# A change to a kernel

A Trainium2 kernel in raw Bass. Each change is traced through the code before it is run; then its result is given, and at the end why.

## The inputs

From the reference program:

~~~python
D_MODEL = 1024
BATCH = 1
SEQ = 2048
DEPTH = 1
CHUNK = 64
ROPE_THETA = 10000.0
EPS = 1e-6
NEG_INF = -1e30
ATT_HEAD_DIM = 64
ATT_WIDTH = D_MODEL // 2
ATT_HEADS = ATT_WIDTH // ATT_HEAD_DIM
ATT_KV_HEADS = ATT_HEADS // 4
ATT_GROUP = ATT_HEADS // ATT_KV_HEADS
KV_WIDTH = ATT_KV_HEADS * ATT_HEAD_DIM
WINDOW = 128
WINDOW_CHUNKS = WINDOW // CHUNK
WIN_KEYS = WINDOW_CHUNKS * CHUNK
HGRN_WIDTH = D_MODEL - ATT_WIDTH
HGRN_EXPAND = 128
HGRN_HEADS = HGRN_WIDTH // HGRN_EXPAND
HGRN_HEAD_K = HGRN_EXPAND
HGRN_HEAD_V = HGRN_WIDTH // HGRN_HEADS
D_MIX = ATT_WIDTH + HGRN_WIDTH
_IN_SIZES = (ATT_WIDTH, KV_WIDTH, KV_WIDTH, ATT_WIDTH,
             HGRN_WIDTH, HGRN_WIDTH, HGRN_WIDTH, HGRN_WIDTH)
P_IN = int(sum(_IN_SIZES))
SPLIT_POINTS = tuple(int(v) for v in np.cumsum(_IN_SIZES)[:-1])
kernel_name = "hybrid_swa_sink_hgrn2_block"
_drawn_inputs = setup_inputs
def setup_inputs(seed: int = 0) -> dict:
    key = jax.random.key(seed)
    ks = jax.random.split(key, 8)
    x = jax.random.normal(ks[0], (BATCH, SEQ, D_MODEL), jnp.float32)
    w_norm_pre = 1.0 + 0.01 * jax.random.normal(ks[1], (DEPTH, D_MODEL), jnp.float32)
    w_in = jax.random.normal(ks[2], (DEPTH, D_MODEL, P_IN), jnp.float32) * D_MODEL ** -0.5
    attn_sinks = 0.5 * jax.random.normal(ks[3], (DEPTH, ATT_HEADS), jnp.float32)
    hgrn_lb = 0.1 * jax.random.normal(ks[4], (DEPTH + 1, HGRN_WIDTH), jnp.float32)
    hgrn_norm = 1.0 + 0.01 * jax.random.normal(ks[5], (DEPTH, HGRN_HEAD_V), jnp.float32)
    w_out = jax.random.normal(ks[6], (DEPTH, D_MIX, D_MODEL), jnp.float32) * D_MIX ** -0.5
    w_norm_post = 1.0 + 0.01 * jax.random.normal(ks[7], (DEPTH, D_MODEL), jnp.float32)
    return {"x": x, "w_norm_pre": w_norm_pre, "w_in": w_in, "attn_sinks": attn_sinks,
            "hgrn_lb": hgrn_lb, "hgrn_norm": hgrn_norm, "w_out": w_out,
            "w_norm_post": w_norm_post}
def setup_inputs(seed=0):
    import zlib
    import numpy as np
    out = dict(_drawn_inputs(seed))
    spreads = {}
    factors = {'w_norm_pre': 3.397, 'attn_sinks': 64.0, 'hgrn_norm': 37.797, 'w_norm_post': 46.243}
    for name, (base, spread) in spreads.items():
        noise = np.random.default_rng([zlib.crc32(name.encode()), seed]).standard_normal(out[name].shape)
        drawn = base * np.exp(spread * noise) if base else spread * noise
        out[name] = __import__('jax').numpy.asarray(drawn.astype(out[name].dtype))
    for name, factor in factors.items():
        out[name] = (out[name] * factor).astype(out[name].dtype)
    return out
~~~

## The kernel

This version passes the check below. Parts that the changes do not touch are left out, as marked.

~~~python
import math
from contextlib import ExitStack
import numpy as np
import concourse.bass as bass
from concourse import mybir
FP32 = mybir.dt.float32
FP32R = mybir.dt.float32r
INT32 = mybir.dt.int32
ALU = mybir.AluOpType
ACT = mybir.ActivationFunctionType
AX = mybir.AxisListType
P = 128
SEQ, D_MODEL = 2048, 1024
N = 512
TILES = SEQ // N
KT = D_MODEL // P
CHUNK = 64
CHUNKS = N // CHUNK
PAIRS = N // P
HEADS = 4
QT = 4
# ... lines 22 to 27 left out
H0 = Z0 + QT
OUT0 = H0 + 4 * HEADS
WT = OUT0 + KT
# ... lines 31 to 55 stand in the diff
    return FAST_ROWS[w - OUT0] if t >= FAST and w >= OUT0 else w
SCORES0 = Z0 + 2
PAIR0 = H0 + 3
XSQ = [s for s in range(PAIR0 + 3, OUT0) if (s - 1 - H0) % 4 != 0][:KT]
MIXA = {SCORES0 + CHUNKS + 4: (0, 1), SCORES0 + CHUNKS + 5: (2, 3)}
H_PARTS = {OUT0 + 1: (0, 1, 2), OUT0 + 2: (3, 4, 5), OUT0 + 3: (6, 7)}
# ... lines 62 to 72 stand in the diff
    return H0 + 4 * h + 1
def value(h):
    return H0 + 4 * h + 2
def gate(h):
    return H0 + 4 * h + 3
def out_step(h):
    return gate(h) + (4 if h < HEADS - 1 else 2)
def before(i):
    return next((j for j in range(i - 1, -1, -1) if SPLIT_SLOT[j] == SPLIT_SLOT[i]), None)
def split_at(s):
    return [w for w in (s + 2, s + 3) if w - s == (2 if w % WT in (0, 1, 2, 31, 32, 33) else 3)]
def splits(t, s):
    return [t * WT + w for w in split_at(s) if 2 < t * WT + w < FRESH]
LATE = 6
FRESH = WT + LATE
DVE_LOW = range(3, FRESH)
FIRST_SPLIT = 2
ENTRY = [(w, k - lag, part) for first, last in ((0, 4), (4, 6), (6, 8)) for w in (K_TILE, V_TILE)
         for k in range(first, last + 1) for lag, part in ((0, 0), (1, 1), (1, 2)) if first <= k - lag < last]
Y_POOL = (0, 2)
P_STEP = SCORES0 + 2 * PAIRS - 1
# ... lines 94 to 106 stand in the diff
        def sb(name, shape, dt=FP32):
            return ctx.enter_context(nc.sbuf_tensor(name, [P] + shape, dt))
        def sem(name):
            return ctx.enter_context(nc.semaphore(name))
        raw_at = (nc.sbuf_base + 31) // 32 * 32
        sb("raw_area", [6, KT, P])
        w_raw = nc.alloc_sbuf_tensor_at("w_raw", [P, RAW_SLOTS, KT, P], FP32, offset=raw_at)
        s_hi, s_lo = (nc.alloc_sbuf_tensor_at(n, [P, 3, QT, 2 * P], FP32R, offset=raw_at + i * 12 * QT * 2 * P)
                      for i, n in enumerate(("s_hi", "s_lo")))
# ... lines 116 to 118 left out
        w_hi, w_lo = (sb(n, [max(SPLIT_SLOT) + 1, KT, P], FP32R) for n in ("w_hi", "w_lo"))
# ... lines 120 to 163 left out
        a11, a21 = q_gate[:, QT:, 0:2 * P], q_gate[:, QT:, 2 * P:]
        s3 = q_gate[:, 0:2, :].rearrange("p q (k n) -> p (q k) n", k=2)
# ... lines 166 to 169 left out
        t_hi = [mix[:, 2 * i:2 * i + 2, :] for mix in (mix_hi, mix_lo) for i in range(2)]
# ... lines 171 to 173 left out
        bank = [ctx.enter_context(nc.psum_tensor(f"bank{i}", [P, N], FP32)) for i in range(4)]
        head_b = bank[3]
        score_b, turn_b = (ctx.enter_context(nc.psum_tensor(n, [P, 2, N], FP32)) for n in ("score_b", "turn_b"))
# ... lines 177 to 180 left out
        x_bank, w_bank = (score_b[:, 0, :], turn_b[:, 0, :]), (bank[2], bank[1])
# ... lines 182 to 187 left out
        w_saved = [sem(f"w_saved{i}") for i in range(max(SPLIT_SLOT) + 1)]
        w_ready = [sem(f"w_ready{i}") for i in range(max(SPLIT_SLOT) + 1)]
        res_loaded = sem("res_loaded")
        stored = [sem(f"stored{i}") for i in range(2)]
        def count(name, per_tile):
            return Count(sem(name), per_tile)
        tile_done = Count(sem("tile_done"), FAST_WT, WT - 2)
        half_done = Count(sem("half_done"), 3, 0)
        x_summed, y_done, values_turned = count("x_summed", 1), count("y_done", 8), count("values_turned", 1)
        scored, turned, weighed = (count(n, PAIRS) for n in ("scored", "turned", "weighed"))
        kv_turned, a_done, u_done = (count(n, HEADS) for n in ("kv_turned", "a_done", "u_done"))
        o_done, o_summed = count("o_done", HEADS), count("o_summed", HEADS)
        hi_split, swapped = count("hi_split", WT), count("swapped", len(ROPE_TILES))
        gate_ln, gate_sig = (count(n, QT + HEADS) for n in ("gate_ln", "gate_sig"))
        f_ln, f_sig, f_log, f_exp = (count(n, HEADS) for n in ("f_ln", "f_sig", "f_log", "f_exp"))
        p_exp, p_turned, v_win_ready = count("p_exp", PAIRS), count("p_turned", PAIRS), count("v_win_ready", 1)
        kv_ready, o_squared, o_rstd = (count(n, HEADS) for n in ("kv_ready", "o_squared", "o_rstd"))
        mixa_hi, mixh_hi = count("mixa_hi", QT), count("mixh_hi", HEADS)
        x_squared, h_hi_done = count("x_squared", KT), count("h_hi_done", KT)
        y_squared, x_rstd, y_rstd = count("y_squared", 8), count("x_rstd", 1), count("y_rstd", 4)
        act_step = count("act_step", 2 * (QT + HEADS) + 2 * HEADS + HEADS + 1 + 4)
        tile_read = count("tile_read", OUT0)
        roped = count("roped", len(ROPE_TILES))
        gate_arg = count("gate_arg", QT + HEADS)
        f_gate, f_scan = count("f_gate", HEADS), count("f_scan", HEADS)
        a_masked, state_done, carried, o_gated, head_mixed = (count(n, HEADS) for n in ("a_masked", "state_done", "carried", "o_gated", "head_mixed"))
        m_sub, gated = (count(n, PAIRS) for n in ("m_sub", "gated"))
# ... lines 215 to 221 stand in the diff
        s_made, s_high, s_low = (Count(sem(n), HEADS, 0) for n in ("s_made", "s_high", "s_low"))
        a_sum, y_kept, y_took, y_posted = (Count(sem(n), i, 0) for n, i in (("a_sum", 1), ("y_kept", 6), ("y_took", 8), ("y_posted", 8)))
        t_raw, t_sum, t_high, t_low, t_saved = (sem(n) for n in ("t_raw", "t_sum", "t_high", "t_low", "t_saved"))
        lo_split = count("lo_split", WT)
        k_mid_done, o_low = count("k_mid_done", HEADS), count("o_low", HEADS)
# ... lines 227 to 233 stand in the diff
        pool_setup = sem("pool_setup")
        def loaded(sems, uses, tile, i, n=1):
            return (sems, tile * (16 * n * uses) + 16 * n * (i + 1))
        def wait_raw(engine, i):
            engine.wait_ge(w_loaded[i % RAW_SLOTS], 16 * (i // RAW_SLOTS + 1))
        def uses(slot, start, end):
            return SPLIT_SLOT[start:end].count(slot)
        def wait_saved(engine, i):
            slot = SPLIT_SLOT[i]
            engine.wait_ge(w_saved[slot], 32 * uses(slot, LATE, min(i, FRESH)))
        def wait_slot(engine, i):
            if before(i) is None:
# ... lines 246 to 249 left out
            elif v in (OUT0 + 3, WT - 1):
                engine.wait_ge(y_done.sem, y_done.after(tile, 3 if v == OUT0 + 3 else 7))
            else:
                engine.wait_ge(tile_done.sem, tile_done.after(tile, v - (v > OUT0 + 3)))
# ... lines 254 to 275 left out
        def _(sp):
            def load_x(tile, k):
                if k == 0:
                    sp.wait_ge(h_lo_done.sem, h_lo_done.after(tile - 1, -1))
                    sp.wait_ge(x_squared.sem, x_squared.after(tile - 1, -1))
                    sp.wait_ge(finished.sem, finished.after(tile - 2, -1))
                    sp.wait_ge(finished_pool.sem, finished_pool.after(tile - 2, -1))
# ... lines 283 to 290 left out
            def save_split(i):
                w, slot = i % WT, SPLIT_SLOT[i]
                sp.wait_ge(lo_split.sem, lo_split.after(0, 0) + i)
                for part, rows in ((w_hi, kept[0]), (w_lo, kept[1])):
                    sp.dma_start(rows[w * P:(w + 1) * P, :].rearrange("p (k m) -> p k m", k=KT),
                                 part[:, slot, :, :].bitcast(FP32)).then_inc(w_saved[slot], 16)
            def load_split(tile, w):
                slot, row = SPLIT_SLOT[index(tile, w)], rows_of(tile, w)
                wait_slot(sp, index(tile, w))
                wait_saved(sp, index(tile, w))
                if w == P7A and tile == FAST:
                    sp.wait_ge(t_saved, 16 * 2 * T_TILES)
# ... lines 303 to 305 left out
            def load_sums(j):
                if j == 0:
                    sp.wait_ge(lo_split.sem, lo_split.after(0, 0) + FRESH - 1)
                else:
                    sp.wait_ge(t_saved, 16 * T_TILES)
                for r, w in enumerate((B11, B21, B12, B22)):
                    sp.dma_start(w_raw[:, r, :, :], weights[(w + j) * P:(w + j + 1) * P, :].rearrange("p (k m) -> p k m", k=KT)).then_inc(t_raw, 16)
            def save_sums(j):
                sp.wait_ge(t_high, 4 * (j + 1))
                sp.wait_ge(t_low, 4 * (j + 1))
                for r, w in enumerate((T1, T4, T3, T2)):
                    rows = slice((w + j) * P, (w + j + 1) * P)
                    sp.dma_start(kept[0][rows, :].rearrange("p (k m) -> p k m", k=2), t_hi[r].bitcast(FP32)).then_inc(t_saved, 16)
                    sp.dma_start(kept[1][rows, :].rearrange("p (k m) -> p k m", k=KT), w_raw[:, r, :, :]).then_inc(t_saved, 16)
# ... lines 320 to 323 left out
            def load_residual(t, half):
# ... lines 325 to 327 left out
                else:
                    sp.wait_ge(h_lo_done.sem, h_lo_done.after(t, -1))
                    sp.wait_ge(x_squared.sem, x_squared.after(t, -1))
                    sp.wait_ge(finished.sem, finished.after(t - 1, -1))
                    sp.wait_ge(finished_pool.sem, finished_pool.after(t - 1, -1))
# ... lines 333 to 350 left out
            for t in range(TILES):
                for w in range(tiles_of(t)):
                    i = index(t, w)
# ... lines 354 to 360 left out
                        load_tables(0)
                    if w - H0 in range(0, KT, 2) and t + 1 < TILES:
# ... lines 363 to 375 stand in the diff
                if pool_pieces:
                    sp.wait_ge(finished_pool.sem, finished_pool.after(TILES - 1, pool_pieces - 1))
                sp.dma_start(out[bass.ds((TILES - 1) * N + b * P, P), cols[0] * N:(cols[-1] + 1) * N].rearrange("p (h n) -> p h n", n=N),
                              q_gate[:, 2 * b + cols[0]:2 * b + cols[-1] + 1, :]).then_inc(stored[b // 2], 16)
            sp.wait_ge(stored[0], 32 * TILES + 48)
            sp.wait_ge(stored[1], 48 * TILES + 32)
        @block.tensor
        def _(pe):
            for c in (tile_done, half_done, x_summed, y_done, values_turned, scored, turned, weighed, kv_turned, a_done, u_done, o_done, o_summed):
                c.start(pe)
            def sum_x(tile):
                if tile <= FAST:
                    pe.wait_ge(y_read.sem, y_read.after(tile, -4))
                else:
                    pe.wait_ge(y_posted.sem, y_posted.after(tile, -1))
# ... lines 391 to 398 left out
            def products(t, w, m, last):
                k, part = m // 3, m % 3
# ... lines 401 to 415 left out
            def scores(t, q):
                if q == 0:
                    pe.wait_ge(roped.sem, roped.after(t, QT))
                    if t <= FAST:
                        pe.wait_ge(y_read.sem, y_read.after(t, -1))
                    else:
                        pe.wait_ge(y_posted.sem, y_posted.after(t, -2))
# ... lines 423 to 436 left out
            def turn(t, q):
                pe.wait_ge(gated.sem, gated.after(t, q - 1))
# ... lines 439 to 446 left out
            def weigh(t, q):
                pe.wait_ge(p_turned.sem, p_turned.after(t, q))
                if q == PAIRS - 1 and t >= DVE_TURN:
                    pe.wait_ge(gated.sem, gated.after(t, q - 1))
# ... lines 451 to 456 left out
            def turn_values(t):
                pe.wait_ge(tile_read.sem, tile_read.after(t, V_TILE))
                pe.wait_ge(y_read.sem, y_read.after(t, -2))
# ... lines 460 to 462 left out
            def turn_head(t, h):
                pe.wait_ge(m_sub.sem, m_sub.after(t, PAIRS - 1 if gate(h) >= SCORES0 + CHUNKS else (gate(h) - SCORES0) // 2))
# ... lines 465 to 541 left out
            def out_plain(t):
# ... lines 543 to 547 left out
                for i, (k, b) in enumerate(order):
                    for part in range(3):
                        between(t, OUT0 + (3 * i + part) // step, (3 * i + part) % step)
                        if part == 0 and i % 8 == 0:
                            wait_split(pe, t, OUT0 + i // 8)
                        if part == 0 and k == 0 and b:
                            pe.wait_ge(tile_read.sem, tile_read.after(t, OUT0 - 4 + b))
# ... lines 555 to 563 left out
                for w in range(4):
                    wait_split(pe, t, OUT0 + 4 + w)
# ... lines 566 to 571 left out
            def unit_waits(t, n, w, k, i):
# ... lines 573 to 576 left out
                if (w, k, i) == (P7A, 0, 0):
                    pe.wait_ge(mixa_lo.sem, mixa_lo.after(t, QT - 1))
                    pe.wait_ge(tile_read.sem, tile_read.after(t, OUT0 - 3))
                if (w, k, i) == (P7A, 0, 1):
                    pe.wait_ge(tile_read.sem, tile_read.after(t, OUT0 - 1))
# ... lines 582 to 635 left out
            for t in range(TILES):
                if t == 0:
                    for w, k, part in ENTRY:
                        if k == 0 and part == 0:
                            pe.wait_ge(y_read.sem, y_read.after(0, (2, 3)[w] - 8))
# ... lines 641 to 655 left out
                for w in range(0 if t else V_TILE + 1, OUT0):
                    wait_split(pe, t, w)
                    if w < 4 and t <= FAST:
                        pe.wait_ge(y_read.sem, y_read.after(t, (2, 3, 1, 7)[w] - 8))
# ... lines 660 to 673 left out
        def _(act):
# ... lines 675 to 685 left out
            def split_hi(i):
# ... lines 687 to 689 left out
                act.activation(w_hi[:, SPLIT_SLOT[i], :, :], w_raw[:, i % RAW_SLOTS, :, :], ACT.Copy).then_inc(hi_split.sem, 1)
# ... lines 691 to 723 left out
            def square_x(tile, k):
# ... lines 725 to 727 left out
                dst = x_acc if k == 0 else x_sq
                act.activation(dst[:, :], x_in[:, k, :], ACT.Square).then_inc(x_squared.sem, 1)
            def round_h(tile, k):
                act.activation(h_hi[:, k, :], x_in[:, k, :], ACT.Copy, scale=w_pre[:, k:k + 1]).then_inc(h_hi_done.sem, 1)
            def square_y(t, half, b):
                i = 4 * half + b
                act.wait_ge(y_done.sem, y_done.after(t, i))
                act.wait_ge(y_squared.sem, y_squared.after(t, i - 1))
                act.activation(f_c[:, :], y_bank[half][b][:, :], ACT.Square, accum_out=y_sq[:, i:i + 1]).then_inc(y_squared.sem, 1)
            def keep(t, i, src, dst):
                act.activation(dst, src, ACT.Copy).then_inc(y_kept.sem, 1)
            def square_fast(t, i, src, column):
                act.wait_ge(y_squared.sem, y_squared.after(t, i - 1))
                act.activation(f_c[:, :], src, ACT.Square, accum_out=y_sq[:, column:column + 1]).then_inc(y_squared.sem, 1)
            def scale_of(t, i, b):
                if i == 0:
                    act.wait_ge(y_biased.sem, y_biased.after(t, 0))
                act.wait_ge(y_squared.sem, y_squared.after(t, 4 + i))
                rstd(t, y_sq[:, 4 + b:5 + b], y_scale[:, b:b + 1], D_MODEL, y_bias[:, b:b + 1]).then_inc(y_rstd.sem, 1)
            def sums_high(k):
                act.wait_ge(t_sum, k + 1)
                if k == 4:
                    act.wait_ge(t_saved, 16 * T_TILES)
                r = (0, 2, 3, 1)[k % 4]
                act.activation(t_hi[r], w_raw[:, r, :, :].rearrange("p k m -> p (k m)").rearrange("p (k n) -> p k n", k=2), ACT.Copy).then_inc(t_high, 1)
            act.wait_ge(vec_loaded, 16)
            act.wait_ge(x_head, 16)
            def first_hi(w, half):
                k = slice(half * KT // 2, (half + 1) * KT // 2)
                act.wait_ge(w_half[w] if half == 0 else w_loaded[w], 16)
                act.activation(w_hi[:, w, k, :], w_raw[:, w, k, :], ACT.Copy).then_inc(hi_half[w] if half == 0 else hi_split.sem, 1)
# ... lines 759 to 775 left out
            for t in range(TILES):
                links[0] = 0
                for s in range(WT):
# ... lines 779 to 789 left out
                    if s - 1 in ROPE_TILES:
                        r = ROPE_TILES.index(s - 1)
                        dst = (f_b, f_d)[r % 2]
# ... lines 793 to 795 left out
                        if r == 0 and t > FAST:
                            act.wait_ge(y_posted.sem, y_posted.after(t, -1))
# ... lines 798 to 824 left out
                    if z is not None:
# ... lines 826 to 833 left out
                    for head in range(HEADS):
                        if s == out_step(head) + 2:
                            act.wait_ge(head_mixed.sem, head_mixed.after(t, head))
                            act.activation(mix_hi[:, QT + head, :], h_mix[:, :], ACT.Copy).then_inc(mixh_hi.sem, 1)
                        if t >= FAST and s == out_step(head) + (3 if head < HEADS - 1 else 2):
                            act.wait_ge(s_made.sem, s_made.after(t, head))
# ... lines 840 to 849 stand in the diff
                        exp_scores(t, q)
                    if kind == 0:
                        act.wait_ge(f_gate.sem, f_gate.after(t, h))
# ... lines 853 to 855 left out
                    if t >= FAST and s == out_step(HEADS - 1):
                        act.wait_ge(tile_done.sem, tile_done.after(t, P1B))
                        for i in range(2):
                            keep(t, i, x_bank[i], p1[i])
                    for head in range(HEADS):
                        if s == out_step(head):
# ... lines 862 to 868 left out
                        if s == out_step(head) + 1:
# ... lines 870 to 891 left out
                    if t >= FAST and s in MIXA:
                        first = MIXA[s][0] == 0
                        act.wait_ge(gated.sem, gated.after(t, PAIRS - 1)) if first else act.wait_ge(a_sum.sem, a_sum.after(t, 0))
                        if t == FAST and first:
                            act.wait_ge(t_saved, 16 * 2 * T_TILES)
                        act.activation(mix_hi[:, 0:QT, 0:2 * P] if first else mix_hi[:, 0:QT, 2 * P:], a11 if first else s3,
# ... lines 898 to 903 stand in the diff
                    if s == OUT0 + 4 and t < FAST:
                        for b in range(4):
                            square_y(t, 0, b)
                if t < FAST:
                    for b in range(4):
                        square_y(t, 1, b)
                        if b == 0:
                            act.wait_ge(y_biased.sem, y_biased.after(t, 0))
                        act.wait_ge(y_squared.sem, y_squared.after(t, 4 + b))
                        rstd(t, y_sq[:, 4 + b:5 + b], y_scale[:, b:b + 1], D_MODEL, y_bias[:, b:b + 1]).then_inc(y_rstd.sem, 1)
                else:
                    act.wait_ge(half_done.sem, half_done.after(t, 0))
                    keep(t, 2, x_bank[0], u2[0])
                    act.wait_ge(tile_done.sem, tile_done.after(t, P6B))
                    keep(t, 3, x_bank[1], u2[1])
# ... lines 919 to 935 left out
                    act.wait_ge(tile_done.sem, tile_done.after(t, P3B))
                    square_fast(t, 7, x_bank[1], 5)
                    scale_of(t, 3, 1)
                if t + 1 < TILES:
# ... lines 940 to 943 left out
                    for b, cols, pieces, pool_pieces in STORES if t >= FAST else PLAIN_STORES:
                        act.wait_ge(finished.sem, finished.after(t, pieces - 1))
                        if pool_pieces:
                            act.wait_ge(finished_pool.sem, finished_pool.after(t, pool_pieces - 1))
# ... lines 948 to 951 left out
        def _(dve):
# ... lines 953 to 961 left out
            def low_h(tile, k):
                dve.wait_ge(h_hi_done.sem, h_hi_done.after(tile, k))
                dve.scalar_tensor_tensor(h_lo[:, k, :], x_in[:, k, :], w_pre[:, k:k + 1], h_hi[:, k, :],
                                         ALU.mult, ALU.subtract).then_inc(h_lo_done.sem, 1)
            def split_lo(i):
# ... lines 967 to 970 left out
                dve.tensor_tensor(w_lo[:, s, :, :], w_raw[:, i % RAW_SLOTS, :, :], w_hi[:, s, :, :], ALU.subtract).then_inc(lo_split.sem, 1)
# ... lines 972 to 976 left out
            def first_lo(w, half):
                k = slice(half * KT // 2, (half + 1) * KT // 2)
                dve.wait_ge(*((hi_half[w], 1) if half == 0 else (hi_split.sem, hi_split.after(0, w))))
                dve.tensor_tensor(w_lo[:, w, k, :], w_raw[:, w, k, :], w_hi[:, w, k, :],
                                  ALU.subtract).then_inc(lo_half[w] if half == 0 else lo_split.sem, 1)
# ... lines 982 to 991 left out
            dve.tensor_tensor(w_lo[:, 2, :, :], w_raw[:, 2, :, :], w_hi[:, 2, :, :], ALU.subtract).then_inc(lo_split.sem, 1)
# ... lines 993 to 995 left out
            dve.tensor_tensor(lb_e[:, HEADS:], lb_in[:, HEADS:], lb_m[:, :], ALU.subtract).then_inc(dve_setup, 1)
# ... lines 997 to 1002 left out
            dve.tensor_tensor(x_acc[:, :], q_gate[:, 0, :], q_gate[:, 1, :], ALU.add).then_inc(x_added.sem, x_added.per_tile)
# ... lines 1004 to 1039 left out
            def gate_first(t, i):
                dve.wait_ge(gate_ln.sem, gate_ln.after(t, i))
                dve.scalar_tensor_tensor(g_a[:, :], g_b[:, :], 0.0, g_a[:, :], ALU.min, ALU.subtract).then_inc(gate_arg.sem, 1)
            def gate_second(t, i, dst):
                dve.wait_ge(gate_sig.sem, gate_sig.after(t, i))
                if i < QT:
                    dve.tensor_tensor(dst, g_b[:, :], g_a[:, :], ALU.mult).then_inc(gate_done.sem, 1)
                else:
                    dve.scalar_tensor_tensor(dst, g_b[:, :], w_head, g_a[:, :], ALU.mult, ALU.mult).then_inc(gate_done.sem, 1)
# ... lines 1049 to 1089 left out
            def softmax_first(t, q):
# ... lines 1091 to 1104 left out
                if t == 0 and q == 0:
                    for c, keys in ((0, slice(0, CHUNK)), (1, slice(0, P))):
                        last = dve.tensor_tensor(by_chunk(probs[:, :, :])[:, :, c, :, keys], by_chunk(src)[:, :, c, :, keys],
                                                 by_chunk(wide(s_max[:, :]))[:, :, c, :, keys], ALU.subtract)
                else:
                    last = dve.tensor_tensor(probs[:, :, :], src, wide(s_max[:, :]), ALU.subtract)
# ... lines 1111 to 1121 left out
            def copy_y(t, half, b):
                dve.wait_ge(y_squared.sem, y_squared.after(t, 4 * half + b))
                dve.tensor_tensor(q_gate[:, 2 * b + half, :], y_bank[half][b][:, :], w_post_t[:, half, :], ALU.mult).then_inc(y_read.sem, 1)
            def sum_head(t, h):
                dve.wait_ge(head_mixed.sem, head_mixed.after(t, h))
                dve.wait_ge(s_low.sem, s_low.after(t, h - 1))
                dve.tensor_tensor(s_tmp[:, S2, :], h_mix[:, 2 * P:], s3[:, h, :], ALU.subtract).then_inc(s_step, 1)
# ... lines 1129 to 1134 stand in the diff
                dve.tensor_tensor(q_gate[:, 2 * b + half, :], src, w_post_t[:, half, :], ALU.mult).then_inc(y_posted.sem, 1)
# ... lines 1136 to 1141 stand in the diff
                for i in range(2):
                    took(t, i, p1[i], p1[i], y_pair[i][:, :])
                dve.wait_ge(mixa_lo.sem, mixa_lo.after(t, QT - 1))
                dve.wait_ge(s_low.sem, s_low.after(t, HEADS - 1))
                for i in range(2):
                    dve.wait_ge(y_took.sem, y_took.after(t, i))
                    post(t, i, p1[i], i, 0)
# ... lines 1149 to 1151 left out
                dve.wait_ge(tile_done.sem, tile_done.after(t, P4B))
# ... lines 1153 to 1155 left out
                for i in range(2):
                    dve.wait_ge(y_took.sem, y_took.after(t, 4 + i))
                    post(t, 2 + i, u2[i], 2 + i, 0)
                dve.wait_ge(y_squared.sem, y_squared.after(t, 3))
                dve.tensor_scalar(y_bias[:, :], y_sq[:, 0:4], 1.0 / D_MODEL, EPS, ALU.mult, ALU.add).then_inc(y_biased.sem, 1)
                for i in range(2):
                    dve.wait_ge(y_kept.sem, y_kept.after(t, 4 + i))
                    took(t, 6 + i, u4[i], u4[i], w_bank[i][:, :])
# ... lines 1164 to 1187 stand in the diff
            for t in range(TILES):
                links[0] = 0
                for s in range(WT):
                    q, odd = divmod(s - SCORES0, 2)
                    h_of, kind = divmod(s - 1 - H0, 4) if H0 < s <= OUT0 else (0, None)
                    if kind == 3:
                        mask_head(t, h_of)
                    if s - 2 in ROPE_TILES:
                        rope_turn(t, ROPE_TILES.index(s - 2))
# ... lines 1197 to 1211 left out
                            dve.transpose(g_a[:, :], v_t[:, :]).then_inc(values_flipped, 1)
                    for h in range(HEADS):
                        if s == out_step(h) + 1:
# ... lines 1215 to 1221 stand in the diff
                                dve.tensor_tensor(mix_lo[:, KT - 1, :], h_mix[:, :], mix_hi[:, KT - 1, :], ALU.subtract).then_inc(mixh_lo.sem, 1)
                            if h == HEADS - 1 and t >= FAST:
                                dve.wait_ge(s_high.sem, s_high.after(t, h))
                                dve.tensor_tensor(s_lo[:, :, h, :], s_tmp, s_hi[:, :, h, :], ALU.subtract).then_inc(s_low.sem, 1)
# ... lines 1226 to 1241 left out
                    for k in H_PARTS.get(s, ()) if t + 1 < TILES else ():
# ... lines 1243 to 1249 left out
                    if kind == 0:
                        dve.wait_ge(f_ln.sem, f_ln.after(t, h_of))
                        dve.scalar_tensor_tensor(f_a[:, :], f_b[:, :], 0.0, f_a[:, :], ALU.min, ALU.subtract).then_inc(f_arg.sem, 1)
                    if s == SCORES0 + 2 * PAIRS + 2:
                        q = PAIRS
                    if odd and 1 <= q < PAIRS or s == SCORES0 + 2 * PAIRS + 2:
                        gates = q_gate[:, QT:, pair(q - 1)].rearrange("p j (c n) -> p j c n", c=2)
                        dve.wait_ge(weighed.sem, weighed.after(t, q - 1))
                        if q == 1:
# ... lines 1259 to 1267 stand in the diff
                    if kind == 1:
                        dve.wait_ge(f_exp.sem, f_exp.after(t, h_of))
                        dve.wait_ge(a_done.sem, a_done.after(t, h_of - 1))
# ... lines 1271 to 1290 left out
                    if s == SCORES0 + 2 * PAIRS + 2:
                        dve.tensor_copy(k_t[:, 0, PAIRS, :], k_t[:, 1, PAIRS - 1, :])
                        dve.tensor_copy(v_win[64:128, 0, :], v_win[64:128, CHUNKS - 1, :])
                    if kind == 0:
                        dve.wait_ge(f_log.sem, f_log.after(t, h_of))
                        then(t, dve.tensor_tensor_scan(f_c[:, :], reset[:, :], f_b[:, :], 0.0, ALU.mult, ALU.add))
                        then(t, dve.tensor_copy(g_mid[:, :], by_pair(f_c[:, :])[:, :, CHUNK - 1]))
                        dve.tensor_tensor(by_pair(f_c[:, :]), by_pair(f_c[:, :]), g_mid[:, :].unsqueeze(2).broadcast_to([P, PAIRS, P]),
# ... lines 1299 to 1304 stand in the diff
                    if s == OUT0 + 4 and t < FAST:
                        for b in range(4):
                            copy_y(t, 0, b)
                        dve.tensor_scalar(y_bias[:, :], y_sq[:, 0:4], 1.0 / D_MODEL, EPS, ALU.mult, ALU.add).then_inc(y_biased.sem, 1)
                if t >= FAST:
                    out_fast(t)
                    continue
                for b in range(4):
                    if b == 3 and t + 1 < TILES:
                        dve.wait_ge(x_high, t + 1)
                        dve.tensor_tensor(mix_lo[:, 0, :], x_acc[:, :], mix_hi[:, 0, :], ALU.subtract).then_inc(x_low, 1)
# ... lines 1316 to 1318 left out
                    dve.wait_ge(y_rstd.sem, y_rstd.after(t, b))
                    dve.wait_ge(y_read.sem, y_read.after(t, 4 + b))
                    for half in range(b in Y_POOL, 2):
                        finish_y(t, b, half)
            assert links[0] == dve_step.per_tile - HEADS, links[0]
        @block.gpsimd
        def _(pool):
            for c in (lo_split, o_low, mixa_lo, mixh_lo, x_added,
                      y_scaled, finished_pool, s_low):
                c.start(pool)
            def split_lo(i):
# ... lines 1330 to 1332 left out
                s = SPLIT_SLOT[i]
                pool.tensor_tensor(w_lo[:, s, :, :], w_raw[:, i % RAW_SLOTS, :, :], w_hi[:, s, :, :], ALU.subtract).then_inc(lo_split.sem, 1)
            def add_x(tile, k):
# ... lines 1336 to 1353 stand in the diff
            pool.memset(a_t[:, :], 0.0)
            pool.memset(probs[:, :, :].rearrange("p (g c h) m -> p g c h m", g=2, c=2)[:, :, 0, :, CHUNK:], NEG_INF).then_inc(pool_setup, 1)
            pool.wait_ge(lo_split.sem, lo_split.after(0, 2))
            for t in range(TILES):
                for s in range(WT):
                    q, odd = divmod(s - SCORES0, 2)
                    h_of, kind = divmod(s - 1 - H0, 4) if H0 < s <= OUT0 else (0, None)
                    for h in range(HEADS):
                        if s == out_step(h) + 1:
                            pool.wait_ge(o_squared.sem, o_squared.after(t, h))
# ... lines 1364 to 1371 stand in the diff
                        pool.wait_ge(mixa_hi.sem, mixa_hi.after(t, 1 if first else QT - 1))
                        pool.tensor_tensor(mix_lo[:, 0:QT, cols], a11 if first else s3, mix_hi[:, 0:QT, cols], ALU.subtract).then_inc(mixa_lo.sem, 2)
                    for j in MIXA.get(s - 1, ()) if t < FAST else ():
                        pool.wait_ge(mixa_hi.sem, mixa_hi.after(t, j))
                        pool.tensor_tensor(mix_lo[:, j, :], q_gate[:, QT + j, :], mix_hi[:, j, :], ALU.subtract).then_inc(mixa_lo.sem, 1)
                    for h in range(HEADS):
                        if s == out_step(h) + 3 and h < HEADS - 1:
                            pool.wait_ge(mixh_hi.sem, mixh_hi.after(t, h))
                            pool.tensor_tensor(mix_lo[:, QT + h, :], h_mix[:, :], mix_hi[:, QT + h, :],
                                               ALU.subtract).then_inc(mixh_lo.sem, 1)
                        if t >= FAST and s == out_step(h) + 4 and h < HEADS - 1:
                            pool.wait_ge(s_high.sem, s_high.after(t, h))
                            pool.tensor_tensor(s_lo[:, :, h, :], s_tmp, s_hi[:, :, h, :], ALU.subtract).then_inc(s_low.sem, 1)
# ... lines 1385 to 1400 stand in the diff
    starts = np.cumsum([0, 512, 128, 128, 512, 512, 512, 512])
    q_a, k_a, v_a, z_a, q_r, f_r, i_r, z_r = (int(v) for v in starts)
# ... lines 1403 to 1407 left out
    columns = np.concatenate(columns, axis=1).reshape(KT, P, OUT0, P).transpose(2, 1, 0, 3)
    rows = [w_out[head(0, j + QT * g)] for j in range(QT) for g in range(2)] + [w_out[512:]]
    rows = np.concatenate(rows, axis=0).reshape(4, 2, P, 2, N).transpose(3, 0, 2, 1, 4)
    return np.concatenate([columns.reshape(OUT0 * P, KT * P), rows.reshape(KT * P, KT * P)], axis=0)
def rope_tables():
# ... lines 1413 to 1417 left out
    tiled = lambda a: np.ascontiguousarray(a.reshape(P, TILES, N).transpose(1, 0, 2).reshape(TILES * P, N), dtype=np.float32)
# ... lines 1419 to 1445 left out
~~~

## The check

Each version is built for the chip and then run in the instruction-level simulator with its race detector on. The run must end, and the outputs must be finite and agree with the reference within bounds. A version can fail by a data race, a semaphore race, a deadlock, NaN or inf, wrong values, a read of memory that it has not written, or a refusal by the build. The simulator fills memory that was never written with NaN and refuses most reads of bytes that still belong to an earlier tile.

## Change 1, to the kernel above

~~~diff
--- before.py
+++ after.py
@@ -31,25 +31,26 @@
 ROPE_TILES = [K_TILE] + [Q0 + j for j in range(QT)]
 RAW_SLOTS = 4
 SPLIT_SLOT = [s for r in (4, 4, 4, 4, 4, 4, 4, 3, 3) for s in range(r)]
-FAST = 1
+FAST = 2
 T_TILES = 8
 B11, B21, B12, B22 = OUT0, OUT0 + 2, OUT0 + 4, OUT0 + 6
 T1, T3, T2, T4 = WT, WT + 2, WT + 4, WT + 6
 P1A, P1B, P7A, P7B, P2A, P6A, P4A, P2B, P6B, P4B, P5A, P5B, P3A, P3B = range(OUT0, OUT0 + 14)
 FAST_ROWS = [B11, B11 + 1, T3, T3 + 1, B21, T2, T4, B21 + 1, T2 + 1, T4 + 1, T1, T1 + 1, B22, B22 + 1]
 FAST_WT = OUT0 + len(FAST_ROWS)
-SPLIT_SLOT = SPLIT_SLOT + [w % 4 for w in range(FAST_WT)] * (TILES - FAST)
-assert WT == 34 and OUT0 == 26 and FAST_WT % 4 == 0 and FAST == 1
+SPLIT_SLOT = SPLIT_SLOT * FAST + [w % 4 for w in range(FAST_WT)] * (TILES - FAST)
+assert WT == 34 and OUT0 == 26 and FAST_WT % 4 == 0 and FAST == 2
 UNITS = [(w, k, i) for w, ks in ((P1A, (0, 1)), (P1B, (2, 3)), (P7A, (0, 1)), (P7B, (2, 3)), (P2A, (0, 1)), (P6A, (0, 1)), (P4A, (0, 1)))
          for k in ks for i in range(2)]
-UNITS += [(w, k, i) for k in (2, 3) for w in (P2B, P6B, P4B) for i in range(2)]
+UNITS += [(w, k, i) for w in (P2B, P6B, P4B) for k in (2, 3) for i in range(2)]
 UNITS += [(P5A, k, i) for k in (0, 1) for i in range(2)] + [(P5B, k, i) for i in range(2) for k in (2, 3)]
 UNITS += [(w, k, i) for i in range(2) for w, ks in ((P3A, (0, 1)), (P3B, (2, 3))) for k in ks]
 S1, S2, S4 = range(3)
 def index(t, w):
-    return w if t == 0 else WT + (t - FAST) * FAST_WT + w
+    return t * WT + w if t < FAST else FAST * WT + (t - FAST) * FAST_WT + w
 def where(i):
-    return (0, i) if i < WT else (FAST + (i - WT) // FAST_WT, (i - WT) % FAST_WT)
+    t, w = divmod(i, WT)
+    return (t, w) if t < FAST else (FAST + (i - FAST * WT) // FAST_WT, (i - FAST * WT) % FAST_WT)
 def tiles_of(t):
     return WT if t < FAST else FAST_WT
 def rows_of(t, w):
@@ -62,11 +63,12 @@
 XSUM = 2
 V_TURN = SCORES0
 V_PLACE = tuple(range(V_TILE + 1, V_TILE + 5))
-STORES = ((2, (0, 1), 1, 1), (3, (0,), 2, 0), (3, (1,), 3, 0), (0, (0, 1), 4, 2), (1, (0, 1), 6, 0))
-LAST_STORES = STORES[:-1] + ((1, (0,), 5, 0), (1, (1,), 6, 0))
+STORES = ((2, (0, 1), 2, 0), (3, (0,), 3, 0), (3, (1,), 4, 0), (0, (0, 1), 6, 0), (1, (0, 1), 8, 0))
+LAST_STORES = STORES[:-1] + ((1, (0,), 7, 0), (1, (1,), 8, 0))
 PLAIN_STORES = ((0, (0, 1), 1, 1), (1, (0, 1), 3, 0), (2, (0, 1), 4, 2), (3, (0,), 5, 0), (3, (1,), 6, 0))
-SUMS_IN, SUMS_OUT = (6, 13), (11, 18)
-SUMS_AT = (5, 11)
+SUMS_IN, SUMS_OUT = 6, 12
+SUMS_AT = 5
+RES_AT = ((WT - 3, WT - 1),) * FAST + ((P3B, P3B),) * (TILES - FAST - 1) + ((H0, H0 + 1),)
 def forget(h):
     return H0 + 4 * h
 def query(h):
@@ -94,13 +96,14 @@
 DVE_TURN = 1
 FILL = {1: 1, 2: 2}
 class Count:
-    def __init__(self, sem, per_tile, first=None):
-        self.sem, self.per_tile, self.first = sem, per_tile, per_tile if first is None else first
+    def __init__(self, sem, per_tile, early=None):
+        early = per_tile if early is None else early
+        self.sem, self.sizes, self.per_tile = sem, [early] * FAST + [per_tile] * (TILES - FAST), max(early, per_tile)
     def start(self, engine):
         engine.sem_inc(self.sem, self.per_tile)
     def after(self, tile, i):
-        assert -(self.first or self.per_tile if tile == 1 else self.per_tile) <= i < (self.per_tile if tile else self.first)
-        return self.per_tile + (self.first + (tile - 1) * self.per_tile if tile else 0) + i + 1
+        assert -self.per_tile <= i < self.sizes[tile]
+        return self.per_tile + sum(self.sizes[:tile]) + i + 1
 def hybrid_block(nc, x, x_rows, weights, cos, sin, vectors, w_post, squares, out, kept):
     ctx = ExitStack()
     with ctx:
@@ -215,7 +218,7 @@
         h_lo_done = count("h_lo_done", KT)
         gate_done = count("gate_done", QT + HEADS)
         f_arg, f_d_scaled = count("f_arg", HEADS), count("f_d_scaled", HEADS)
-        y_read, y_biased, finished = count("y_read", 8), count("y_biased", 1), count("finished", 8 - len(Y_POOL))
+        y_read, y_biased, finished = count("y_read", 8), count("y_biased", 1), Count(sem("finished"), 8, 8 - len(Y_POOL))
         dve_step = count("dve_step", 1 + len(ROPE_TILES) + PAIRS * 5 + HEADS * 8)
         dve_setup, lb_step, s_step = sem("dve_setup"), sem("lb_step"), sem("s_step")
         act_setup, sum_step, vec_loaded = sem("act_setup"), sem("sum_step"), sem("vec_loaded")
@@ -227,7 +230,7 @@
         p_normed = count("p_normed", PAIRS)
         mixa_lo, mixh_lo = count("mixa_lo", QT), count("mixh_lo", HEADS)
         x_added = count("x_added", KT - 1)
-        y_scaled, finished_pool = count("y_scaled", 2), count("finished_pool", 2)
+        y_scaled, finished_pool = count("y_scaled", 2), Count(sem("finished_pool"), 0, 2)
         k_blocks, v_blocks = sem("k_blocks"), sem("v_blocks")
         x_high, x_low = sem("x_high"), sem("x_low")
         values_flipped, v_rows = sem("values_flipped"), sem("v_rows")
@@ -363,13 +366,13 @@
                         load_x(t + 1, w - H0)
                     if w == OUT0 and t + 1 < TILES:
                         load_tables(t + 1)
-                    if t == FAST and w in SUMS_IN:
-                        load_sums(SUMS_IN.index(w))
-                    if t == FAST and w in SUMS_OUT:
-                        save_sums(SUMS_OUT.index(w))
-                    if w == (P3A if t >= FAST else WT - 3):
+                    if FAST - 1 <= t <= FAST and w == SUMS_IN:
+                        load_sums(t - FAST + 1)
+                    if FAST - 1 <= t <= FAST and w == SUMS_OUT:
+                        save_sums(t - FAST + 1)
+                    if w == RES_AT[t][0]:
                         load_residual(t, 0)
-                    if w == tiles_of(t) - 1:
+                    if w == RES_AT[t][1]:
                         load_residual(t, 1)
             for b, cols, pieces, pool_pieces in LAST_STORES:
                 sp.wait_ge(finished.sem, finished.after(TILES - 1, pieces - 1))
@@ -840,10 +843,9 @@
                             if t == FAST and head == 0:
                                 act.wait_ge(t_saved, 16 * 2 * T_TILES)
                             act.activation(s_hi[:, :, head, :], s_tmp, ACT.Copy).then_inc(s_high.sem, 1)
-                    if t == FAST:
-                        for j, first in enumerate(SUMS_AT):
-                            for k in (0, 1) if s == first + 2 else (2, 3) if s == first + 3 else ():
-                                sums_high(4 * j + k)
+                    if FAST - 1 <= t <= FAST and s in (SUMS_AT + 1, SUMS_AT + 2):
+                        for k in range(2):
+                            sums_high(4 * (t - FAST + 1) + 2 * (s - SUMS_AT - 1) + k)
                     for i in splits(t, s) if s > K_TILE + 1 or s + t == 0 else ():
                         split_hi(i)
                     if not odd and 0 <= q < PAIRS:
@@ -898,6 +900,8 @@
                                        ACT.Copy).then_inc(mixa_hi.sem, 2)
                     for j in MIXA.get(s, ()) if t < FAST else ():
                         act.wait_ge(gated.sem, gated.after(t, PAIRS - 1))
+                        if t == FAST - 1 and j == 0:
+                            act.wait_ge(t_saved, 16 * T_TILES)
                         act.activation(mix_hi[:, j, :], q_gate[:, QT + j, :], ACT.Copy).then_inc(mixa_hi.sem, 1)
                     if s in XSQ and t + 1 < TILES:
                         square_x(t + 1, XSQ.index(s))
@@ -1129,6 +1133,19 @@
                 dve.tensor_tensor(s_tmp[:, S1, :], h_mix[:, 2 * P:], a21[:, h, :], ALU.add)
                 dve.wait_ge(s_step, (t - FAST) * HEADS + h + 1)
                 dve.tensor_tensor(s_tmp[:, S4, :], h_mix[:, 0:2 * P], s_tmp[:, S2, :], ALU.subtract).then_inc(s_made.sem, 1)
+            def sum_weights(j, part):
+                raw = lambda r: w_raw[:, r, :, :]
+                if part < 2:
+                    dve.wait_ge(t_raw, 64 * (j + 1))
+                    for k, dst, a, b in ((0, 0, 2, 0), (1, 2, 3, 2)) if part == 0 else ((2, 3, 3, 0), (3, 1, 1, 3)):
+                        if k:
+                            dve.wait_ge(t_sum, 4 * j + k)
+                        dve.tensor_tensor(raw(dst), raw(a), raw(b), ALU.subtract).then_inc(t_sum, 1)
+                else:
+                    dve.wait_ge(t_sum, 4 * j + 4)
+                    for k, r in ((0, 0), (1, 2)) if part == 2 else ((2, 3), (3, 1)):
+                        dve.wait_ge(t_high, 4 * j + k + 1)
+                        dve.tensor_tensor(raw(r), raw(r), t_hi[r].rearrange("p k n -> p (k n)").rearrange("p (k m) -> p k m", m=P), ALU.subtract).then_inc(t_low, 1)
             def took(t, i, dst, a, b):
                 dve.tensor_tensor(dst, a, b, ALU.add).then_inc(y_took.sem, 1)
             def post(t, i, src, b, half):
@@ -1136,6 +1153,9 @@
             def finish_y(t, b, half):
                 y = q_gate[:, 2 * b + half, :]
                 dve.scalar_tensor_tensor(y, y, y_scale[:, b:b + 1], x_in[:, 2 * b + half, :], ALU.mult, ALU.add).then_inc(finished.sem, 1)
+            def post_last(t, i):
+                dve.wait_ge(y_squared.sem, y_squared.after(t, 6 + i))
+                post(t, 6 + i, x_bank[i], i, 1)
             def out_fast(t):
                 dve.wait_ge(tile_done.sem, tile_done.after(t, P2B))
                 dve.wait_ge(y_kept.sem, y_kept.after(t, 1))
@@ -1164,24 +1184,16 @@
                 for i in range(2):
                     dve.wait_ge(y_took.sem, y_took.after(t, 6 + i))
                     post(t, 4 + i, u4[i], 2 + i, 1)
+                for i in range(2) if t + 1 < TILES else ():
+                    post_last(t, i)
                 dve.wait_ge(res_loaded, t * 32 + 32)
-                dve.wait_ge(y_posted.sem, y_posted.after(t, 5))
-                dve.wait_ge(y_rstd.sem, y_rstd.after(t, 0))
-                finish_y(t, 2, 1)
-                dve.wait_ge(y_rstd.sem, y_rstd.after(t, 1))
-                finish_y(t, 3, 0)
-                finish_y(t, 3, 1)
-                dve.wait_ge(y_squared.sem, y_squared.after(t, 6))
-                post(t, 6, x_bank[0], 0, 1)
-                dve.wait_ge(y_rstd.sem, y_rstd.after(t, 2))
-                dve.wait_ge(y_posted.sem, y_posted.after(t, 6))
-                finish_y(t, 0, 1)
-                dve.wait_ge(y_squared.sem, y_squared.after(t, 7))
-                post(t, 7, x_bank[1], 1, 1)
-                dve.wait_ge(y_rstd.sem, y_rstd.after(t, 3))
-                finish_y(t, 1, 0)
-                dve.wait_ge(y_posted.sem, y_posted.after(t, 7))
-                finish_y(t, 1, 1)
+                for i, b in enumerate((2, 3, 0, 1)):
+                    if t + 1 == TILES and b < 2:
+                        post_last(t, b)
+                    dve.wait_ge(y_rstd.sem, y_rstd.after(t, i))
+                    finish_y(t, b, 0)
+                    dve.wait_ge(y_posted.sem, y_posted.after(t, (6, 7, 4, 5)[b]))
+                    finish_y(t, b, 1)
                 if t + 1 < TILES:
                     dve.wait_ge(x_high, t + 1)
                     dve.tensor_tensor(mix_lo[:, 0, :], x_acc[:, :], mix_hi[:, 0, :], ALU.subtract).then_inc(x_low, 1)
@@ -1215,7 +1227,7 @@
                             gate_head(t, h)
                         if s == out_step(h) + 2:
                             mix_head(t, h)
-                            if t >= FAST:
+                            if t >= FAST and h == HEADS - 1:
                                 sum_head(t, h)
                             if h == HEADS - 1:
                                 dve.wait_ge(mixh_hi.sem, mixh_hi.after(t, h))
@@ -1259,9 +1271,6 @@
                             dve.wait_ge(gate_done.sem, gate_done.after(t, QT - 1))
                         dve.tensor_tensor(gates, att_o.rearrange("p (c j n) -> p j c n", c=2, j=QT), gates,
                                           ALU.mult).then_inc(gated.sem, 1)
-                        if q == PAIRS and t >= FAST:
-                            dve.wait_ge(gated.sem, gated.after(t, PAIRS - 1))
-                            dve.tensor_tensor(s3, a11, a21, ALU.subtract).then_inc(a_sum.sem, 1)
                     for h in range(HEADS):
                         if s == out_step(h) - 1 and h < HEADS - 1:
                             carry_head(t, h)
@@ -1299,6 +1308,15 @@
                                           ALU.subtract).then_inc(f_scan.sem, 1)
                     if s == gate(0) and t >= DVE_TURN:
                         turn_keys(t, 0)
+                    if s == SCORES0 + 2 * PAIRS + 2 and t >= FAST:
+                        dve.wait_ge(gated.sem, gated.after(t, PAIRS - 1))
+                        dve.tensor_tensor(s3, a11, a21, ALU.subtract).then_inc(a_sum.sem, 1)
+                    for h in range(HEADS - 1):
+                        if s == out_step(h) + 2 and t >= FAST:
+                            dve.wait_ge(a_sum.sem, a_sum.after(t, 0))
+                            sum_head(t, h)
+                    if FAST - 1 <= t <= FAST and 0 <= s - SUMS_AT < 4:
+                        sum_weights(t - FAST + 1, s - SUMS_AT)
                     for i in splits(t, s) if t or kind not in (0, 1) else ():
                         if i in DVE_LOW:
                             split_lo(i)
@@ -1336,18 +1354,6 @@
                 pool.wait_ge(x_squared.sem, x_squared.after(tile, k))
                 pool.wait_ge(x_added.sem, x_added.after(tile, k - 2))
                 pool.tensor_tensor(x_acc[:, :], x_acc[:, :], x_sq[:, :], ALU.add).then_inc(x_added.sem, 1)
-            def sum_weights(j):
-                raw = lambda r: w_raw[:, r, :, :]
-                pool.wait_ge(t_raw, 64 * (j + 1))
-                for k, (dst, a, b) in enumerate(((0, 2, 0), (2, 3, 2), (3, 3, 0), (1, 1, 3))):
-                    if k > 1:
-                        pool.wait_ge(t_sum, 4 * j + k)
-                    pool.tensor_tensor(raw(dst), raw(a), raw(b), ALU.subtract).then_inc(t_sum, 1)
-                for k, r in enumerate((0, 2, 3, 1)):
-                    pool.wait_ge(t_high, 4 * j + k + 1)
-                    if k == 0:
-                        pool.wait_ge(t_sum, 4 * j + 4)
-                    pool.tensor_tensor(raw(r), raw(r), t_hi[r].rearrange("p k n -> p (k n)").rearrange("p (k m) -> p k m", m=P), ALU.subtract).then_inc(t_low, 1)
             pool.memset(carry[:, :, :], 0.0)
             pool.memset(k_t[:, 0, PAIRS, :], 0.0)
             pool.memset(v_win[:, 0, :], 0.0)
@@ -1364,8 +1370,6 @@
                             pool.tensor_tensor(o_sq_lo, o_sq[:, :], o_sq_hi, ALU.subtract).then_inc(o_low.sem, 1)
                     if s - 1 in XSQ[1:] and t + 1 < TILES:
                         add_x(t + 1, XSQ.index(s - 1))
-                    if t == FAST and s in SUMS_AT:
-                        sum_weights(SUMS_AT.index(s))
                     if t >= FAST and s - 1 in MIXA:
                         first = MIXA[s - 1][0] == 0
                         cols = slice(0, 2 * P) if first else slice(2 * P, N)
@@ -1385,16 +1389,15 @@
                     for i in splits(t, s):
                         if i not in DVE_LOW:
                             split_lo(i)
-                if t < FAST:
-                    pool.wait_ge(y_read.sem, y_read.after(t, 3))
+                if t >= FAST:
+                    continue
+                pool.wait_ge(y_read.sem, y_read.after(t, 3))
                 pool.wait_ge(res_loaded, t * 32 + 32)
-                for i, b in enumerate(Y_POOL if t < FAST else (2, 0)):
+                for b in Y_POOL:
                     y = q_gate[:, 2 * b, :]
-                    pool.wait_ge(y_rstd.sem, y_rstd.after(t, b if t < FAST else 2 * i))
-                    if t >= FAST:
-                        pool.wait_ge(y_posted.sem, y_posted.after(t, b))
+                    pool.wait_ge(y_rstd.sem, y_rstd.after(t, b))
                     pool.tensor_tensor(y, y, y_scale[:, b:b + 1].broadcast_to([P, N]), ALU.mult).then_inc(y_scaled.sem, 1)
-                    pool.wait_ge(y_scaled.sem, y_scaled.after(t, i))
+                    pool.wait_ge(y_scaled.sem, y_scaled.after(t, b // 2))
                     pool.tensor_tensor(y, y, x_in[:, 2 * b, :], ALU.add).then_inc(finished_pool.sem, 1)
 def weight_tiles(w_in, w_out):
     head = lambda start, j: slice(start + 64 * j, start + 64 * j + 64)
~~~

### Trace

1. The diff, hunk by hunk.
 - Constants: FAST 1 to 2; SPLIT_SLOT repeats its plain part; UNITS order changes for P2B/P6B/P4B; `index` and `where` cover two plain tiles.
 - Schedule constants: STORES, LAST_STORES, SUMS_IN, SUMS_OUT, SUMS_AT, new RES_AT.
 - `Count`: per-tile size list `sizes`, new `after`.
 - `finished` becomes `Count(sem, 8, 6)`; `finished_pool` becomes `Count(sem, 0, 2)`.
 - SP: one load and one save of weight sums in each of tiles 1 and 2; the residual moves to RES_AT.
 - ACT: `sums_high` at s = 6, 7; a `t_saved` wait at tile 1's MIXA.
 - DVE: `sum_weights` moves here from Pool (w_raw, t_hi, t_sum, t_low); `post_last` is new; `out_fast` finishes all eight pieces; `a_sum` and `sum_head` move later within the step.
 - Pool: `sum_weights` is removed, and the output tail stays only for plain tiles.

2. Weight indices. The plain pattern is 7 × 4 + 2 × 3 = 34 entries, so two copies give 68, then 2 × 40. `index(1, 5)` = 39 and `index(2, 0)` = 68. `where(68)`: divmod gives t = 2, so (2 + 0, 0). `where(39)` = (1, 5). Entries 34 to 39 have slots 0, 1, 2, 3, 0, 1 in both versions, so `uses(slot, LATE, FRESH)` is unchanged. Closed.

3. Weight sums, j = 0 in tile 1. `load_sums(0)` waits for `lo_split.after(0, 0) + FRESH - 1`, that is all 40 splits. Split 39 comes from `splits(1, 2)`, before s = 5, so DVE does not wait on its own later work. DVE at s = 5 makes sums 1 and 2, at s = 6 sums 3 and 4. ACT at s = 6 takes k = 0, 1 (t_sum 1, 2) and at s = 7 takes k = 2, 3. DVE at s = 7 waits t_sum 4 and t_high 1, 2; at s = 8, t_high 3, 4. SP at w = 12 waits for 4 and 4. No cycle here.

4. Does j = 1 overwrite anything live? `load_sums(1)` waits t_saved 128, which is 8 DMAs × 16 from `save_sums(0)`, the full count that the Trainium skill's DMA page says means all data landed. `sums_high(4)` waits the same. Tile 1's mix_hi write waits `16 * T_TILES` under `t == FAST - 1 and j == 0`, and Pool's mix_lo write waits `mixa_hi` behind it. In tile 2 mix_hi and s_hi wait 256. For the sums' own data, closed by those waits.

5. Moved `sum_head` for heads 0 to 2 reads s3, written by the `a_sum` subtraction. It now waits `a_sum.after(t, 0)`, incremented by an instruction earlier in DVE's order. The read has a semaphore wait as well as order. Closed. Head 3 comes in a later step, after those waits.

6. Finish counts in fast tiles. DVE emits `finish_y` for b = 2, 3, 0, 1 with two halves each: 8. STORES ask pieces 2, 3, 4, 6, 8, so i is at most 7 < `sizes[t]` = 8. Pool emits nothing there, and pool_pieces is 0. In plain tiles: 6 on DVE, 2 on Pool, PLAIN_STORES at most 6 and 2. The stored totals match per tile.

7. `Count.after` for ordinary tiles. tile_done: `sizes` = [32, 32, 40, 40], per_tile 40. `after(1, 0)` = 40 + 32 + 1 = 73; `after(2, 0)` = 105. These agree with 32 increments per plain tile on top of a start of 40. Non-negative tiles are consistent.

8. Are there callers with a negative tile? `load_x(tile, k)` has, at k == 0, `sp.wait_ge(finished.sem, finished.after(tile - 2, -1))` and the like for `finished_pool`. The SP loop calls `load_x(t + 1, w - H0)` when `w - H0 in range(0, KT, 2)`. At t = 0, w = H0 this is `load_x(1, 0)`, so the call is `finished.after(-1, -1)`.
 Old formula: per_tile 6, first 6: 6 + (6 + (-2)·6) + (-1) + 1 = 0. The wait passes at once.
 New formula: the assert is -8 <= -1 < `sizes[-1]` = 8, which holds. `sum(self.sizes[:-1])` is not empty: with sizes [6, 6, 8, 8] it is 6 + 6 + 8 = 20. The value is 8 + 20 + 0 = 28.
 For `finished_pool`: sizes [2, 2, 0, 0], per_tile 2; the assert is -2 <= -1 < 0, which holds; the value is 2 + 4 + 0 = 6.

9. Can `finished` reach 28 while SP stands there? Its start is at most one per_tile, 8. Tile 0 adds 6 (`finish_y` for 8 halves less Y_POOL's 2), giving 14; tile 1 gives 20; tile 2 is needed for 28. SP is stopped in its tile 0 iteration at w = H0, before it has issued the x of tile 1, since the wait stands ahead of the loads in `load_x`. SP's queue does not go round a wait. Without x of tile 1, ACT's `square_x(1, k)` and `round_h` have no data and tile 1 cannot start. So `finished` stays at or below 14. SP also issues the residual of tile 0 later, at `RES_AT[0]` = (31, 33), and Pool waits `res_loaded` >= 32 before its finishing adds; that cannot arrive either. A cycle: SP waits for work of tile 2, which waits for SP.

10. Could omitted lines rescue it? The four waits follow `if k == 0:` directly in the printed text, the call is unconditional for t + 1 < TILES, and no printed path gives tile 1 a different argument. An increment of `finished` outside `finish_y` is not printed; the passing version's `finished` total of 6 per tile agrees with none. The old value 0 needed none.

11. `load_residual(0, 0)` carries `finished.after(t - 1, -1)` in its else branch; its condition is left out. If taken with t = 0 it would also ask 28. It lies behind the wait of step 8 in any case.

12. Other places. `half_done`, `a_sum`, `y_kept`, `s_made`, `y_took` and `y_posted` have early size 0 and are printed only under t >= FAST or with t > FAST, so their asserts hold. The DVE operands of `sum_weights` are SBUF tensors with the shapes the Pool version used, legal on VectorE. `post_last` for t + 1 < TILES reads x_bank after `y_squared.after(t, 6 + i)`, as the removed lines did. No build refusal shows.

13. Weighing. The wait for 28 on `finished` (and 6 on `finished_pool`) in tile 0 is met on every schedule, before any fast tile and before any weight sum runs. Everything else examined closes. The forecast is a hang: the negative tile index turns an empty prefix into a sum of three tiles, and SP waits for work that depends on its own later DMAs.

Verdict before the run: it deadlocks (chance of passing: 4 in 100).

### Result

The version deadlocked.

~~~text
DeadlockException: Deadlock detected!
simulate(): machine quiescent with 42 timeline(s) still parked — deadlock:
  core 0 I-5486: parked on SemWait { wait: SyncWait { sync_type: semaphore, id: 107, ant_name: Some("w_loaded1"), wait_mode: sem_ge_imm, wait_value: Some(32), wait_reg: None }, receive_overhead_ns: 8 }
  core 0 I-70: parked on SemWait { wait: SyncWait { sync_type: semaphore, id: 163, ant_name: Some("roped"), wait_mode: sem_ge_imm, wait_value: Some(20), wait_reg: None }, receive_overhead_ns: 0 }
  core 0 I-7368: parked on SemWait { wait: SyncWait { sync_type: semaphore, id: 104, ant_name: Some("tables_loaded"), wait_mode: sem_ge_imm, wait_value: Some(32), wait_reg: None }, receive_overhead_ns: 11 }
  core 0 I-949: parked on SemWait { wait: SyncWait { sync_type: semaphore, id: 162, ant_name: Some("tile_read"), wait_mode: sem_ge_imm, wait_value: Some(27), wait_reg: None }, receive_overhead_ns: 29 }
[cut]
~~~

## Trying a fix

Step 8 found this fault. The cut message shows it on another counter: `roped` has five per tile, so `roped.after(-1, -1)` is 5 + 15 + 0 = 20, I-70's value. That I-70 belongs to `load_tables(0)` is likely; other waits shown, such as `tables_loaded` at 32, fit it.

~~~diff
--- before.py
+++ after.py
@@ -104,5 +104,6 @@
     def after(self, tile, i):
         assert -self.per_tile <= i < self.sizes[tile]
-        return self.per_tile + sum(self.sizes[:tile]) + i + 1
+        done = sum(self.sizes[:tile]) if tile >= 0 else tile * self.per_tile
+        return self.per_tile + done + i + 1
 def hybrid_block(nc, x, x_rows, weights, cos, sin, vectors, w_post, squares, out, kept):
     ctx = ExitStack()
~~~

A negative tile now counts back from the start value, so `roped`, `finished` and `finished_pool` all give 0 for (-1, -1), and the values of tiles 0 to 3 stay as they were. Every caller is covered at once. The run now reaches work the hang hid: the sums split over two tiles, `RES_AT`'s early residual load and `post_last`. A race or a wait cycle there, resting partly on left-out lines, is the main risk. Chance of passing: 73 in 100.

The patched version passed the check.

The patched version passes in the simulator and was not run on a chip. With the negative-tile wait values corrected, the program runs to its end, and no race, deadlock or wrong value shows in the two-tile sums, the `RES_AT` loads or `post_last`. The patch cures the fault in `after` itself and gives up no overlap and no part of the change. That I-70 stands in `load_tables(0)` was a guess at left-out lines.

## Why change 1 failed

The rule comes from the code: a wait for the tile before the first must ask no more than the start value that `start` gives. Before the change, `self.first + (tile - 1) * self.per_tile` protected these lines, because it counted back by one tile and gave 0. A chip would hang too: the waits are ordinary semaphore waits that nothing can meet (not run).

The trace in hindsight. The forecast was right, and step 8 decided it; its 28 for `finished` and 6 for `finished_pool` recount correctly.

Step 9 names the wrong place in "SP is stopped in its tile 0 iteration at w = H0", and step 13 carries it on in "is met on every schedule". H0 is 10, and a wait for the load of weight 5 was still open, so SP likely stopped earlier, at a wait for `roped` to reach 20. The mechanism is the same; the first victim differs. Had SP got past that, the wait for 28 would also have held it (not run).

Step 11 rested on a left-out condition. The patched version's pass bears out steps 2 to 7 and 12 for the simulator.

To carry over. When a counter formula is rewritten as a prefix sum over a list, evaluate it for every caller whose tile argument, such as `tile - 1` or `tile - 2`, can be negative, because a negative slice bound counts from the end of the list and silently sums tiles that have not run. List all counters called so, since the first to block may not be the one found.
